# A change to a kernel

A Trainium2 kernel in raw Bass. Each change is traced through the code before it is run; then its result is given, and at the end why.

## The inputs

From the reference program:

~~~python
D_MODEL = 1024
BATCH = 1
SEQ = 256
DEPTH = 2
D_MIX = D_MODEL
D_POOL = D_MIX // 2
POOL_WINDOWS = (2, 4, 8, 16)
N_POOL_GROUPS = len(POOL_WINDOWS)
POOL_GROUP_DIM = D_POOL // N_POOL_GROUPS
D_ATTN = D_MIX - D_POOL
NA_HEAD_DIM = 32
NA_HEADS = D_ATTN // NA_HEAD_DIM
D_IN = D_POOL + 3 * D_ATTN
GRID_W = 64
NA_KH_MAX = 8
NA_KW = 16
D_FF = 4 * D_MODEL
N_EXPERTS = 8
TOP_K = 2
D_FF_EXPERT = (7 * D_MODEL) // 2
MOE_BLOCK = 256
RMS_EPS = 1e-6
N_DENSE = (DEPTH + 1) // 2
N_MOE = DEPTH // 2
kernel_name = 'hybrid_pool_natten_moe_encoder'
_drawn_inputs = setup_inputs
def setup_inputs(seed: int = 0) -> dict:
    key = jax.random.key(seed)
    ks = jax.random.split(key, 17)
    f32 = jnp.float32
    def nrm(k, shape, scale):
        return jax.random.normal(k, shape, f32) * scale
    def gain(k, shape):
        return 1.0 + 0.05 * jax.random.normal(k, shape, f32)
    return {
        'x': nrm(ks[0], (BATCH, SEQ, D_MODEL), 1.0),
        'mix_norm_pre': gain(ks[1], (DEPTH, D_MODEL)),
        'mix_norm_post': gain(ks[2], (DEPTH, D_MODEL)),
        'ffn_norm_pre': gain(ks[3], (DEPTH, D_MODEL)),
        'ffn_norm_post': gain(ks[4], (DEPTH, D_MODEL)),
        'w_in': nrm(ks[5], (DEPTH, D_MODEL, D_IN), D_MODEL ** -0.5),
        'pool_w': nrm(ks[6], (DEPTH, N_POOL_GROUPS, POOL_GROUP_DIM, POOL_GROUP_DIM), POOL_GROUP_DIM ** -0.5),
        'pool_scale': gain(ks[7], (DEPTH, D_POOL)),
        'na_rpb': nrm(ks[8], (DEPTH, NA_HEADS, 2 * NA_KH_MAX - 1, 2 * NA_KW - 1), 0.1),
        'w_out': nrm(ks[9], (DEPTH, D_MIX, D_MODEL), D_MIX ** -0.5),
        'dense_w_gate': nrm(ks[10], (N_DENSE, D_MODEL, D_FF), D_MODEL ** -0.5),
        'dense_w_up': nrm(ks[11], (N_DENSE, D_MODEL, D_FF), D_MODEL ** -0.5),
        'dense_w_down': nrm(ks[12], (N_DENSE, D_FF, D_MODEL), D_FF ** -0.5),
        'moe_router': nrm(ks[13], (N_MOE, D_MODEL, N_EXPERTS), D_MODEL ** -0.5),
        'moe_w_gate': nrm(ks[14], (N_MOE, N_EXPERTS, D_MODEL, D_FF_EXPERT), D_MODEL ** -0.5),
        'moe_w_up': nrm(ks[15], (N_MOE, N_EXPERTS, D_MODEL, D_FF_EXPERT), D_MODEL ** -0.5),
        'moe_w_down': nrm(ks[16], (N_MOE, N_EXPERTS, D_FF_EXPERT, D_MODEL), D_FF_EXPERT ** -0.5),
    }
def setup_inputs(seed=0):
    import zlib
    import numpy as np
    out = dict(_drawn_inputs(seed))
    spreads = {}
    factors = {}
    for name, (base, spread) in spreads.items():
        noise = np.random.default_rng([zlib.crc32(name.encode()), seed]).standard_normal(out[name].shape)
        drawn = base * np.exp(spread * noise) if base else spread * noise
        out[name] = __import__('jax').numpy.asarray(drawn.astype(out[name].dtype))
    for name, factor in factors.items():
        out[name] = (out[name] * factor).astype(out[name].dtype)
    return out
~~~

## The kernel

This version passes the check below. Parts that the changes do not touch are left out, as marked.

~~~python
from contextlib import ExitStack
import concourse.bass as bass
from concourse import mybir
from concourse.alu_op_type import AluOpType as ALU
ACT = mybir.ActivationFunctionType
AX = mybir.AxisListType
F32 = mybir.dt.float32
F32R = mybir.dt.float32r
I32 = mybir.dt.int32
P = 128
D = 1024
DT = D // P
S = 256
NT = S // P
# ... lines 15 to 17 left out
HEADS = 16
HD = 32
ROWS, COLS = 4, 64
QC = 32
WIN = 40
WIN0 = 24
KWIN = 16
RPB_H, RPB_R = 15 * 31, 31
SEEN = 3 * RPB_R + (WIN - 1) + 8 + 1
WORDS = -(-4 * 4 * SEEN // 32) * 32
RW = 3 * RPB_H + SEEN
MASKED = -1e30
EPS = 1e-6
POOL_PAD = 8
FE = 3584
DBLOCKS = 4096 // C4
NE = 8
CAP = 96
PAIR = 64
ITEM_CAP = (CAP, PAIR, CAP, CAP, PAIR, CAP, CAP, PAIR)
ITEM_RANK = (0, 5, 1, 2, 6, 3, 4, 7)
EXTRA = 5
ITEMS = NE + EXTRA
FH = FE // 2
FJ = FH // 4
DJ = D // 4
FT = FH // P
Q = 32
TG = CAP // Q
GROUPS = 8
RING = 3
STAGE = 3
MIX_LOADS = 6
DENSE_LOADS = 3 * DBLOCKS
MOE0 = 2 * MIX_LOADS + DENSE_LOADS
assert 2 * MOE0 % STAGE == 0
UNIT = FE
SLOTS = 12
H_SLOT = 10
EXTRA_SLOTS = 8
def ffn_order(blocks):
    order = [("gate", 0), ("up", 0)]
    for b in range(1, blocks):
        order += [("gate", b), ("down", b - 1), ("up", b)]
    return order + [("down", blocks - 1)]
DENSE = ffn_order(DBLOCKS)
FILL_ENGINE = (0, 1, 0, 0, 0, 1, 0, 1)
FILLS = (FILL_ENGINE.count(0), FILL_ENGINE.count(1))
UNITS = 3 * DT
EXTRA_TURNS = UNITS // EXTRA_SLOTS
HALF_UNITS = DT // 2
BANKS = 2 * TG
PARTS = BANKS - 1
# ... lines 71 to 77 stand in the diff
K_IOTA = 3 * P
K_MASK = K_IOTA + P
K_EDGE = K_MASK + 2 * WIN
K_LT = K_EDGE + 64
K_KEY = K_LT + 64
K_RANK = K_KEY + NE
K_EID = K_RANK + NE
K_CAP = K_EID + NE
K_ZERO = K_CAP + NE
K_EPS = K_ZERO + 2
K_SUM = K_EPS + 1
K_ALL = K_SUM + NE
def mixing_first_load(layer):
    return layer * (MIX_LOADS + DENSE_LOADS)
def hybrid_encoder(nc, x, mix_pre, mix_post, ffn_pre, ffn_post, w_in, pool_w, pool_scale, rpb,
                   w_out, d_gate, d_up, d_down, router, e_gate, e_up, e_down, consts, out):
    with ExitStack() as ctx:
        def sem(name):
            return ctx.enter_context(nc.semaphore(name))
        plan_top = [-(-nc.sbuf_base // 32) * 32]
        def sb(name, shape, dt=F32, over=None, skip=0):
            size = 4
            for n in shape[1:]:
                size *= n
            if over is None:
                at = plan_top[0]
                plan_top[0] += -(-size // 32) * 32
            else:
                at = addr[over] + skip
            addr[name] = at
            return nc.alloc_sbuf_tensor_at(name, shape, dt, offset=at)
        addr = {}
        bias = sb("bias", [P, HEADS * 2 * ROWS * WIN])
        qT = sb("qT", [P, 4, S])
        kT = sb("kT", [P, 4, S])
        vv = sb("vv", [P, NT, C4])
        win_a = sb("win_a", [P, S + 2 * POOL_PAD])
        ring = sb("ring", [P, RING, 8 * C4])
        w_hi = sb("w_hi", [P, STAGE, 8 * C2], F32R)
        w_lo = sb("w_lo", [P, STAGE, 8 * C2], F32R)
        uT = sb("uT", [P, 4, S + 2 * POOL_PAD])
        pt23 = sb("pt23", [P, 2, D])
        h = sb("h", [P, NT, D])
        gpost = sb("gpost", [P, D])
        win_b = sb("win_b", [P, S + 2 * POOL_PAD])
        router_sb = sb("router_sb", [P, DT, Q])
        rows = sb("rows", [8, P])
        cols = sb("cols", [P, 8])
        assert addr["bias"] + 4 * UNIT * H_SLOT <= addr["h"] and addr["win_b"] <= addr["bias"] + 4 * UNIT * (H_SLOT + 1)
        sb("spare", [P, (addr["bias"] + 4 * UNIT * SLOTS - plan_top[0]) // 4])
        hs = sb("hs", [P, NT, D])
        hT_hi = sb("hT_hi", [P, DT, S], F32R)
        hT_lo = sb("hT_lo", [P, DT, S], F32R)
        gpre = sb("gpre", [P, D])
        cst = sb("cst", [P, K_ALL])
        st = sb("st", [P, 64])
        prob = sb("prob", [P, 2, 4, ROWS, COLS])
        poolw = sb("poolw", [P, 4, P])
        ypT_lo = sb("ypT_lo", [P, 4, S], F32R)
        delta = sb("delta", [P, 4, S])
        negmax = sb("negmax", [P, 2, 4])
        sums = sb("sums", [P, 2, 4])
        rinv = sb("rinv", [P, 2, 4])
        rt = sb("rt", [P, 512])
        item_pos = sb("item_pos", [P, NT, ITEMS + 1])
        item_gate = sb("item_gate", [P, NT, ITEMS + 1])
        cur = sb("cur", [P, 3, NT])
        plan = sb("plan", [1, 8], I32)
        order = sb("order", [1, 8], I32)
        assert plan_top[0] <= nc.sbuf_usable_end
        prob_b = sb("prob_b", [P, 2, 4, ROWS, COLS], over="spare")
        assert addr["prob_b"] + 4 * 8 * ROWS * COLS <= addr["hs"]
        pt01 = sb("pt01", [P, 2, D], over="hs")
        assert max(4 * RW, 3 * WORDS) <= 4 * 2 * D
        rwords = [sb("rwords_a", [P, RW], over="pt23"), sb("rwords_b", [P, RW], over="ypT_lo")]
        words0 = [sb(f"words0_{k}", [P, 4 * SEEN], over="pt23", skip=WORDS * k) for k in range(3)]
        words0.append(sb("words0_3", [P, 4 * SEEN], over="ypT_lo"))
        junk = sb("junk", [P, NT, D], over="hT_lo")
        win_c = sb("win_c", [P, S + 2 * POOL_PAD], over="qT")
        win_d = sb("win_d", [P, S + 2 * POOL_PAD], over="qT", skip=2048)
        hT_full = sb("hT_full", [P, DT, S], over="hT_hi")
        lgT = sb("lgT", [P, S], over="poolw", skip=4 * (DT * CAP + TG * DJ))
        ypT_hi = sb("ypT_hi", [P, 4, S], F32R, over="hT_hi")
        yaT_hi = sb("yaT_hi", [P, 4, S], F32R, over="hT_lo")
        yaT_lo = sb("yaT_lo", [P, 4, S], F32R, over="hT_lo", skip=4 * 4 * S)
        dhid_hi = sb("dhid_hi", [P, 4, S], F32R, over="qT")
        dhid_lo = sb("dhid_lo", [P, 4, S], F32R, over="kT")
        dsilu = sb("dsilu", [P, 2, C4], over="vv")
        facc = sb("facc", [P, NT, D], over="prob")
        hid = sb("hid", [P, 2, TG, FJ], over="hT_hi")
        e = hid[:, :, :, :].rearrange("p h s (t r) -> p h s t r", r=Q)
        hidp = sb("hidp", [P, 2, FT, Q], over="hT_hi", skip=4 * 2 * TG * FJ)
        xT = sb("xT", [P, TG, DT, Q], over="poolw")
        y = sb("y", [P, TG, DJ], over="poolw", skip=4 * DT * CAP)
# ... lines 172 to 178 stand in the diff
        iota = cst[:, K_IOTA:K_IOTA + P]
        key_off = cst[:, K_KEY:K_KEY + NE]
        item_rank = cst[:, K_RANK:K_RANK + NE]
        numbers = cst[:, K_EID:K_EID + NE]
        caps = cst[:, K_CAP:K_CAP + NE]
        quad_sum = cst[:, K_SUM:K_SUM + NE]
        mask = cst[:, K_MASK:K_MASK + 2 * WIN].rearrange("p (b j) -> p b j", b=2)
        edge = cst[:, K_EDGE:K_EDGE + 64].rearrange("p (g s e) -> p g s e", g=4, s=2)
        before = cst[:, K_LT:K_LT + 64].rearrange("p (e f) -> p e f", e=NE)
        biasv = bias[:, :].rearrange("p (h b i j) -> p h b i j", h=HEADS, b=2, i=ROWS)
        def query_order(ap):
            v = ap.rearrange("p (r b c) -> p r b c", b=2, r=ROWS)
            a = [list(d) for d in v.ap]
            return bass.AP(v.tensor, v.offset + QC - 1, a[:-1] + [[-1, QC]])
        def token_order(ap):
            v = ap.rearrange("p (n c) -> p n c", c=QC)
            a = [list(d) for d in v.ap]
            return bass.AP(v.tensor, v.offset + QC - 1, a[:-1] + [[-1, QC]])
        def heads_out(part):
            b, m0, m1 = ((0, 0, 4), (1, 0, 2), (1, 2, 4))[part]
            views = [a[:, m0:m1, :].rearrange("p e (r c) -> p (e r) c", r=ROWS)[:, :, QC * b:QC * (b + 1)]
                     for a in (yaT_hi, yaT_lo)]
            return views + [token_order(pd[:, b * C4 + m0 * P:b * C4 + m1 * P])]
        def probs(g):
            return (prob, prob_b)[g // 4][:, g % 2]
        def pt(k):
            t = pt01 if k < 2 else pt23
            return t[:, k % 2, :].rearrange("p (k m q) -> p k m q", k=2, m=4)
        def columns_half(ap, c):
            return ap.rearrange("p (t n) -> p t n", t=DT)[:, :, c * C2:(c + 1) * C2]
        def halves(seq, rows_first):
            out_ = []
            for c in range(2):
                n = 2 * seq + c
                src = ring[:, seq % RING, :]
                hi, lo = w_hi[:, n % STAGE, :], w_lo[:, n % STAGE, :]
                if rows_first:
                    out_.append((src[:, c * 8 * C2:(c + 1) * 8 * C2], hi, lo))
                else:
                    out_.append((columns_half(src, c), hi.rearrange("p (t n) -> p t n", t=DT),
                                 lo.rearrange("p (t n) -> p t n", t=DT)))
            return out_
        def rows_first(seq):
            j = seq % (MIX_LOADS + DENSE_LOADS)
            return 4 <= j < MIX_LOADS or (j >= MIX_LOADS and DENSE[j - MIX_LOADS][0] == "down")
        psum = ctx.enter_context(nc.psum_tensor("psum", [P, 8 * C4], F32))
        pa, pb, pc, pd = (psum[:, 2 * C4 * n:2 * C4 * (n + 1)] for n in range(4))
        half_landed = [sem(f"half_landed{i}") for i in range(2)]
        w_landed = [sem(f"w_landed{i}") for i in range(RING)]
        unit_landed = [sem(f"unit_landed{i}") for i in range(SLOTS)]
        unit_done = sem("unit_done")
# ... lines 230 to 312 left out
        out_landed = sem("out_landed")
        h_parked = sem("h_parked")
        h_back = sem("h_back")
        gpost_back = sem("gpost_back")
        def wait_fill(eng, layer, f):
            n = FILL_ENGINE[f]
            eng.wait_ge((fill_act, fill_dve)[n], FILLS[n] * layer + FILL_ENGINE[:f + 1].count(n))
        def word_buffer(layer, quarter):
            return rwords[quarter % 2] if layer else words0[quarter]
        def load_rwords(eng, layer, quarter):
            n = 4 * layer + quarter
            first = layer * HEADS * RPB_H + 4 * quarter * RPB_H + 7 * RPB_R + RPB_R // 2 - 8
            if layer:
                eng.wait_ge(bias_part, 2 * (n - 1))
            for r in range(ROWS):
                at = first - RPB_R * r - (QC - 1)
                dst = word_buffer(layer, quarter)[QC * r:QC * (r + 1), :]
                if layer:
                    src = bass.AP(rpb.tensor, at, [[1, QC], [1, RW]])
                else:
                    src = bass.AP(rpb.tensor, at, [[1, QC], [RPB_H, 4], [1, SEEN]])
                    dst = dst.rearrange("p (h n) -> p h n", h=4)
                eng.dma_start(dst, src).then_inc(rwords_landed[layer][quarter], 16)
        def window_delta(eng, link, layer, g, bufs):
            w = 2 << g
            src, n = uT[:, g, :], S + 2 * POOL_PAD
            for k in range(g + 1):
                n -= 1 << k
                dst = bufs[k % 2]
                link(eng.tensor_tensor(dst[:, 0:n], src[:, 0:n], src[:, (1 << k):(1 << k) + n], ALU.add))
                src = dst
            at = POOL_PAD - w // 2
            mean = src[:, at:at + S]
            link(eng.tensor_scalar(mean, mean, 1.0 / w, None, ALU.mult))
            ends = bass.AP(src, mean.offset, [list(mean.ap[0]), [S - 8, 2], [1, 8]])
            link(eng.tensor_tensor(ends, ends, edge[:, g], ALU.mult))
            return eng.tensor_tensor(delta[:, g, :], mean, uT[:, g, POOL_PAD:POOL_PAD + S], ALU.subtract)
        MH = 2 * MOE0
        def quad(j):
            return slice(Q * j, Q * (j + 1))
        def bank(half, s):
            return (pa, pb, pc)[s][:, half * C4:half * C4 + FJ]
        def ready_count(i, half, s, groups):
            return i * BANKS + (half * TG + (TG if s == groups - 1 else s + 1))
        def bank_step(s, groups):
            return TG - s if s == groups - 1 else 1
        def bank_count(half, s, groups):
            return half * TG + s + 1 if groups == TG else (1, 3, 5)[2 * half + s]
        def count_step(half, s, groups):
# ... lines 362 to 371 stand in the diff
        down_out = (pd[:, 0:DJ], pd[:, C4:C4 + DJ], pd[:, DJ:2 * DJ])
        comb_out = (pb[:, 0:C4], pb[:, C4:2 * C4], pc[:, 0:C4], pc[:, C4:2 * C4])
        last_out = (pc[:, 0:C4], pc[:, C4:2 * C4], pd[:, 0:C4], pd[:, C4:2 * C4])
        end_out = ((pa[:, 0:DJ], pa[:, C4:C4 + DJ], pb[:, 0:DJ], pb[:, C4:C4 + DJ]),
                   (pc[:, 0:DJ], pc[:, C4:C4 + DJ], pd[:, 0:DJ], pd[:, C4:C4 + DJ]))
        def by_bank(ap):
            return ap.rearrange("p (b n) -> p b n", b=4)
        total = [psum[:, 4 * C4 * t:4 * C4 * (t + 1)].rearrange("p (b n) -> p b n", b=4)[:, :, 0:DJ] for t in range(NT)]
        block = ctx.enter_context(nc.Block())
        @block.sync
        def _(sp):
            sp.dma_start(h[:, :, :], x[0].rearrange("(t p) n -> p t n", p=P)).then_inc(x_landed, 16)
            sp.dma_start(gpre[:, :], mix_pre[0].partition_broadcast(P)).then_inc(gpre0_landed, 16)
            sp.dma_start(ident, consts[:, K_ID:K_ID + P]).then_inc(ident_landed, 16)
            def load(seq, src, tiles):
                if seq >= RING:
                    sp.wait_ge(split_ready, 2 * (seq - RING) + 2)
                dst = ring[:, seq % RING, :].rearrange("p (t n) -> p t n", t=tiles)
                if seq < 2:
                    sp.dma_start(dst[:, :, 0:C2], src[:, :, 0:C2]).then_inc(half_landed[seq], 16)
                    dst, src = dst[:, :, C2:C4], src[:, :, C2:C4]
                if seq == 1:
                    load_rwords(sp, 0, 0)
                sp.dma_start(dst, src).then_inc(w_landed[seq % RING], 16)
                if seq == 0:
                    sp.dma_start(cst[:, P:K_ALL], consts[:, P:K_ALL]).then_inc(cst_landed, 16)
                if seq == 1:
                    load_rwords(sp, 0, 1)
                if seq == 2:
                    load_rwords(sp, 0, 2)
                    load_rwords(sp, 0, 3)
            def by_tile(w):
                return w.rearrange("(t p) n -> p t n", p=P)
            for layer in range(DEPTH):
                s0 = mixing_first_load(layer)
                wi, wo = by_tile(w_in[layer]), by_tile(w_out[layer])
                for j, c in enumerate((1, 2, 3, 0)):
                    load(s0 + j, wi[:, :, c * C4:(c + 1) * C4], DT)
                load(s0 + 4, wo[:, 4:8, :], 4)
                load(s0 + 5, wo[:, 0:4, :], 4)
                if layer == 0:
                    for j, (what, b) in enumerate(DENSE):
                        cut = slice(b * C4, (b + 1) * C4)
                        if what == "down":
                            load(MIX_LOADS + j, by_tile(d_down[0, cut]), 4)
# ... lines 417 to 432 stand in the diff
            sp.wait_ge(delta_dve_ready, DEPTH)
            load_unit(0, zeroth, 1)
            sp.wait_ge(pv_done, GROUPS * DEPTH)
            sp.wait_ge(delta_ready, 3 * DEPTH)
            for u in range(2, 5):
                sp.wait_ge(split_ready, 2 * (MOE0 - 4 + u))
                load_unit(0, zeroth, u)
            for u in range(5, 9):
                sp.wait_ge(half_done, MH - max(7 - u, 0))
                load_unit(0, zeroth, u)
            sp.wait_ge(rms_post, 2 * 3)
            load_unit(0, zeroth, 9)
            sp.wait_ge(h_parked, 16 * NT)
            sp.wait_ge(hs_ready, 2 * 4)
            load_unit(0, zeroth, 10)
            sp.wait_ge(logits_done, 1)
            load_unit(0, zeroth, 11)
            for u in range(SLOTS, UNITS):
                sp.wait_ge(unit_done, TAKEN[u] + 1)
                load_unit(0, zeroth, u)
            sp.wait_ge(order_ready, 1)
# ... lines 454 to 461 stand in the diff
            sp.wait_ge(plan_ready, 1)
            extra = sp.value_load(plan[0:1, 7:8], min_val=0, max_val=EXTRA)
            with sp.Fori(0, EXTRA) as n:
                with sp.If(n < extra):
                    expert = bass.ds(sp.value_load(plan[0:1, bass.ds(n, 1)], min_val=0, max_val=NE - 1), 1)
                    for u in range(UNITS):
                        sp.wait_ge(unit_done, (n + NE) * UNITS + max(u - EXTRA_SLOTS + 1, 0))
                        load_unit(n + NE, expert, u)
            for t in range(NT):
                sp.wait_ge(h_ready, 2 * 3 + t + 1)
                sp.dma_start(out[0, t * P:(t + 1) * P, :], h[:, t, :]).then_inc(out_landed, 16)
            sp.wait_ge(out_landed, 16 * NT)
        @block.gpsimd
        def _(pool):
            steps = [0]
            def link(ins):
                steps[0] += 1
                ins.then_inc(pool_step, 1)
                pool.wait_ge(pool_step, steps[0])
            def load_gpre(n):
                src = (mix_pre if n % 2 == 0 else ffn_pre)[n // 2]
                pool.wait_ge(hs_ready, 2 * n)
                pool.dma_start(gpre[:, :], src.partition_broadcast(P)).then_inc(gpre_landed, 16)
            def load_gpost(n):
                src = (mix_post if n % 2 == 0 else ffn_post)[n // 2]
                if n:
                    pool.wait_ge(h_ready, 2 * n)
                pool.dma_start(gpost[:, :], src.partition_broadcast(P)).then_inc(gpost_landed, 16)
            def build_bias(layer):
                for quarter in range(4):
                    pool.wait_ge(rwords_landed[layer][quarter], 64)
                    for b in range(2):
                        at = word_buffer(layer, quarter)[:, 8 - 8 * b:]
                        words = bass.AP(at.tensor, at.offset,
                                        [list(at.ap[0]), [RPB_H if layer else SEEN, 4], [RPB_R, ROWS], [1, WIN]])
                        m = mask[:, b, :].unsqueeze(1).unsqueeze(1).broadcast_to([P, 4, ROWS, WIN])
                        first = 8 * (quarter // 2) + quarter % 2
                        pool.tensor_tensor(biasv[:, first:first + 7:2, b], words, m, ALU.add).then_inc(bias_part, 1)
                    if layer and quarter < 2:
                        load_rwords(pool, layer, quarter + 2)
            def window_means(layer):
                wait_fill(pool, layer, 6)
                for g in range(3):
                    if g == 2:
                        wait_fill(pool, layer, 7)
                    window_delta(pool, link, layer, g, (win_a, win_b)).then_inc(delta_ready, 1)
                    pool.wait_ge(delta_ready, 3 * layer + g + 1)
            def plan_items():
# ... lines 510 to 621 left out
        def _(pe):
# ... lines 623 to 630 left out
            def open_half(n, dsts, half):
                w = [a.rearrange("p (t n) -> p t n", t=DT) for a in (w_hi[:, half % STAGE, :], w_lo[:, half % STAGE, :])]
                pe.wait_ge(hT_hi_ready, 4 * n + 4)
                for part in range(2):
                    if half == part == 0:
# ... lines 636 to 638 left out
                    for f in range(2):
                        for dt in range(4 * part, 4 * part + 4):
                            mm(dsts[f], w[0][:, dt, f * P:(f + 1) * P], hT_hi[:, dt, :], start=part == f == dt == 0,
                               stop=False, skip_group_check=True)
                for kind, (k, tok) in ((1, (0, hT_lo)), (2, (1, hT_hi))):
                    if kind == 2:
                        pe.wait_ge(split_ready, half + 1)
                    for f in range(2):
                        for dt in range(DT):
                            if kind == 1 and f == 0 and dt % 4 == 0:
                                pe.wait_ge(hT_ready, 4 * n + 3 + dt // 4)
                            ins = mm(dsts[f], w[k][:, dt, f * P:(f + 1) * P], tok[:, dt, :],
                                     start=False, stop=kind == 2 and dt == DT - 1, skip_group_check=True)
# ... lines 652 to 655 left out
            def transposes(n):
                for t in range(NT):
# ... lines 658 to 660 left out
                    for dt in range(DT):
# ... lines 662 to 665 left out
                        ins = pe.transpose(bank[:, dt * P:(dt + 1) * P], hs[:, t, dt * P:(dt + 1) * P], ident)
                        if dt % 4 == 3:
                            ins.then_inc(hs_tp, 1)
            def mixing(layer):
                h0 = 2 * mixing_first_load(layer)
                def fill(f, part):
                    if part == 0 and f >= 2:
                        wait_fill(pe, layer, f - 2)
                    parts = [w.rearrange("p (t n) -> p t n", t=DT) for w in split_half(h0 + f)]
                    dst = pc[:, (f % 2) * C4 + part * C2:(f % 2) * C4 + (part + 1) * C2]
                    for dt in range(DT):
                        tok = (hT_hi[:, dt, :], hT_lo[:, dt, :])
                        if f in (4, 5):
                            still = [a[:, part * P:(part + 1) * P] for a in tok]
                            moving = [w[:, dt, :] for w in parts]
                        else:
                            still = [w[:, dt, part * P:(part + 1) * P] for w in parts]
                            moving = tok
                        ins = product(dst, still, moving, dt == 0, dt == DT - 1)
                    if part == 1:
                        ins.then_inc(half_done, 1)
                def scores(g):
# ... lines 688 to 693 left out
                    for mi in range(2):
                        for ri in range(2):
# ... lines 696 to 699 left out
                            at = ri * C4 + mi * C2
                            ins = mm(pa[:, at:at + ROWS * WIN], q, k, start=True, stop=True)
# ... lines 702 to 765 left out
                for f in range(4):
                    if f == 0:
                        open_half(2 * layer, (pc[:, 0:C2], pc[:, C2:C4]), h0)
                        continue
# ... lines 770 to 800 left out
            def dense():
# ... lines 802 to 822 left out
                for j, (what, b) in enumerate(DENSE):
                    if what == "down" and b == DBLOCKS - 1:
                        last_down(j, b)
                        continue
                    for c in range(2):
                        if what == "down":
                            pe.wait_ge(dhid_ready, 2 * b + c + 1)
                            for t in range(NT):
                                for f in range(2):
                                    for n in range(2):
                                        ins = down(j, b, c, f, t, n)
                        else:
                            parts = [w.rearrange("p (t n) -> p t n", t=DT) for w in split_half(h0 + 2 * j + c)]
                            if b:
                                pe.wait_ge(dsilu_ready if what == "gate" else dprod_ready, 2 * (b - 1) + c + 1)
                            bank = (pc if what == "gate" else pd)[:, c * C4:(c + 1) * C4]
                            if (j, c) == (0, 0):
                                open_half(1, (bank[:, 0:S], bank[:, S:2 * S]), h0)
                                continue
                            for f in range(2):
                                for dt in range(DT):
                                    ins = product(bank[:, f * S:(f + 1) * S], [w[:, dt, f * P:(f + 1) * P] for w in parts],
                                                  (hT_hi[:, dt, :], hT_lo[:, dt, :]), dt == 0, dt == DT - 1)
                        ins.then_inc(half_done, 1)
            def routing():
                pe.wait_ge(router_landed, 16)
                pe.wait_ge(hT_hi_ready, 4 * 3 + 2)
                for half in range(2):
                    if half:
                        pe.wait_ge(hT_ready, 4 * 3 + 2)
                    for j in range(4):
                        dt = 4 * half + j
                        ins = mm(pb[quad(j), 0:S], router_sb[:, dt, :], hT_full[:, dt, :], start=half == 0, stop=half == 1)
                ins.then_inc(logits_done, 1)
                pe.wait_ge(lgT_ready, 1)
                for t in range(NT):
                    ins = mm(pa[:, t * NE:(t + 1) * NE], lgT[:, t * P:(t + 1) * P], quad_sum, start=True, stop=True)
                ins.then_inc(logits_tp, 1)
                pe.wait_ge(sel0_ready, 1)
                sel0 = rt[:, 70:72]
                mm(pa[:, C4:C4 + 1], tri, sel0[:, 0:1], start=True, stop=True)
                mm(pa[:, C4 + 1:C4 + 2], ones, sel0[:, 0:1], start=True, stop=False)
                mm(pa[:, C4 + 1:C4 + 2], tri, sel0[:, 1:2], start=False, stop=True).then_inc(count0_done, 1)
                gather(0, TG)
                pe.wait_ge(sel_ready, 1)
                sel = rt[:, 16:32].rearrange("p (t e) -> p t e", t=NT)
                mm(pb[:, C4:C4 + NE], tri, sel[:, 0], start=True, stop=True)
                mm(pb[:, C4 + NE:C4 + 2 * NE], ones, sel[:, 0], start=True, stop=False)
                mm(pb[:, C4 + NE:C4 + 2 * NE], tri, sel[:, 1], start=False, stop=True)
                mm(pb[:, C4 + 2 * NE:C4 + 3 * NE], ones, sel[:, 0], start=True, stop=False)
                mm(pb[:, C4 + 2 * NE:C4 + 3 * NE], ones, sel[:, 1], start=False, stop=True).then_inc(count_done, 1)
            def gather(i, groups):
                pe.wait_ge(pick_ready, i + 1)
# ... lines 876 to 882 stand in the diff
            def combine(i, groups, outs):
                pe.wait_ge(y_act, i + 1)
                pe.wait_ge(spread_ready, i + 1)
                for t in range(NT):
                    for s in range(groups):
                        for j in range(4):
                            ins = mm(outs[j][:, t * DJ:(t + 1) * DJ], spread[quad(j), t, s, :], y[quad(j), s, :],
                                     start=s == 0, stop=s == groups - 1)
                ins.then_inc(comb_done, 1)
            def combine_end(i, groups):
                pe.wait_ge(y_act, i + 1)
                pe.wait_ge(spread_ready, i + 1)
                for t in range(NT):
                    if t:
                        for j in range(2, 4):
                            mm(end_out[t][j], ident, facc[:, t, j * DJ:(j + 1) * DJ], start=True, stop=False,
                               skip_group_check=True)
                    for s in range(groups):
                        for j in range(4):
                            ins = mm(end_out[t][j], spread[quad(j), t, s, :], y[quad(j), s, :],
                                     start=False, stop=s == groups - 1, skip_group_check=True)
                    ins.then_inc(comb_done, 1)
            def sum_so_far(i):
                pe.wait_ge(facc_done, ends(i))
                for t in range(NT):
                    for j in range(4 - 2 * t):
                        mm(end_out[t][j], ident, facc[:, t, j * DJ:(j + 1) * DJ], start=True, stop=False,
                           skip_group_check=True)
            def turn_picks(i, groups, bank):
                pe.wait_ge(pickw_ready, i + 1)
                for t in range(NT):
                    for s in range(groups):
                        ins = pe.transpose(bank[:, t * C4 + s * P:t * C4 + (s + 1) * P], pickw[:, t, s * P:(s + 1) * P],
                                           ident)
# ... lines 917 to 923 stand in the diff
                        at = half * FH + j * FJ
                        ins = mm(bank(half, s)[quad(j)], xT[:, s, dt, :], w[:, at:at + FJ],
                                 start=dt == 0, stop=dt == DT - 1)
                    return ins
                def project_hidden(half, u, tiles, s):
                    for t in tiles:
                        for j in range(4):
                            at = t * D + j * DJ
                            w = units[unit_slot(i, u + at // UNIT)][:, at % UNIT:at % UNIT + DJ]
                            ins = mm(down_out[s][quad(j)], e[:, half, s, t, :], w, start=half == t == 0 and s != 2,
                                     stop=half == 1 and t == FT - 1, skip_group_check=s == 2)
                    return ins
                if not first:
                    pe.wait_ge(facc_done, ends(i) if extra else i)
                if extra:
                    gather(i, groups)
                pe.wait_ge(x_ready, i + 1)
                for dt in range(DT):
                    landed(dt)
                    for half in range(2):
                        for s in range(groups):
                            if first and dt == 0 and (half, s) == (1, 1):
                                pe.wait_ge(slots_ready, 1)
                            ins = project_tokens(dt, dt, half, s)
                            if dt == DT - 1 and (half, s) != (1, groups - 1):
                                ins.then_inc(gate_done, count_step(half, s, groups))
                    ins.then_inc(unit_done, 1)
                    if last and dt == 1:
                        combine(i - 1, before, last_out)
                    if last and dt == 3:
                        pe.wait_ge(facc_done, i + 1)
                        turn_picks(i, groups, pc)
                for dt in range(DT):
                    u = DT + dt
                    landed(u)
                    for half in range(2):
                        for s in range(groups):
                            if dt == 0:
                                pe.wait_ge(silu_done, ready_count(i, half, s, groups))
                            ins = project_tokens(dt, u, half, s)
                            if dt == DT - 1 and (half, s) != (1, groups - 1):
                                ins.then_inc(up_done, count_step(half, s, groups))
                    ins.then_inc(unit_done, 1)
                if not first:
                    pe.wait_ge(y_act, i)
                for v in range(0, DT, 2):
                    half, u = v // HALF_UNITS, 2 * DT + v
                    h0 = 2 * DT + half * HALF_UNITS
                    row = 7 * (v % HALF_UNITS) // 2
                    landed(u)
                    for s in range(groups):
                        if v % HALF_UNITS == 0:
                            pe.wait_ge(e_ready, ready_count(i, half, s, groups))
                        project_hidden(half, h0, range(row, row + 3), s)
                    if v == HALF_UNITS:
# ... lines 979 to 988 left out
                    ins.then_inc(unit_done, 1)
                    if v == HALF_UNITS and not (last or extra):
# ... lines 991 to 994 left out
                    ins.then_inc(unit_done, 1)
# ... lines 996 to 1008 left out
            for i in range(NE):
                g = [ITEM_CAP[n] // Q for n in (max(i - 1, 0), i)] + [ITEM_CAP[i + 1] // Q if i + 1 < NE else TG]
# ... lines 1011 to 1016 left out
        def _(act):
# ... lines 1018 to 1031 left out
            def root(s):
                return act.activation(s, s, ACT.Sqrt, scale=1.0 / D, bias=st[:, 40:41])
# ... lines 1034 to 1039 left out
            def first_norm():
                act.wait_ge(x_landed, 16)
                for t in range(NT):
                    counts["squares"] += 1
                    act.activation(hs[:, t, :], h[:, t, :], ACT.Square, accum_out=st[:, t:t + 1]).then_inc(squares, 1)
# ... lines 1045 to 1065 left out
            def root_of_sums(c):
                act.wait_ge(squares, counts["squares"])
                return act.activation(st[:, c:c + 1], st[:, c:c + 1], ACT.Sqrt, scale=1.0 / D,
                                      bias=st[:, 16 + c:17 + c])
# ... lines 1070 to 1099 left out
            def mixing(layer):
# ... lines 1101 to 1111 left out
                def exps(g):
                    b = g // 4
                    act.wait_ge(negmax_ready, GROUPS * layer + g + 1)
                    for m in range(4):
                        p = probs(g)[:, m, :, WIN0 * b:WIN0 * b + WIN]
                        ins = act.activation(p, p, ACT.Exp, scale=-1.0, bias=negmax[:, g % 2, m:m + 1],
# ... lines 1118 to 1124 left out
                def heads(part, pairs):
                    act.wait_ge(pv_done, GROUPS * layer + pairs)
                    hi, _, src = heads_out(part)
# ... lines 1128 to 1185 left out
            def expert_item(i, groups, first=False, last=False, extra=False):
                if last:
                    spread_in(i, groups, pc, i)
                for half in range(2):
                    for s in range(groups):
                        if (half, s) == (1, groups - 1):
                            act.wait_ge(unit_done, i * UNITS + DT)
# ... lines 1193 to 1198 left out
                act.wait_ge(unit_done, i * UNITS + UNITS)
# ... lines 1200 to 1216 left out
            for i in range(NE):
                expert_item(i, ITEM_CAP[i] // Q, first=i == 0, last=i == NE - 1)
# ... lines 1219 to 1225 left out
        def _(dve):
# ... lines 1227 to 1238 left out
            def split_part(k, part):
                src, hi, lo = halves(k // 2, rows_first(k // 2))[k % 2]
                if rows_first(k // 2):
                    cut = (slice(None), slice(part * 4 * C2, (part + 1) * 4 * C2))
                else:
                    cut = (slice(None), slice(part * 4, (part + 1) * 4))
                dve.wait_ge(hi_ready, k + 1)
                ins = dve.tensor_tensor(lo[cut], src[cut], hi[cut].bitcast(F32), ALU.subtract)
                if part:
# ... lines 1248 to 1251 left out
            def first_norm():
                dve.wait_ge(gpre0_landed, 16)
                for t in range(NT):
                    dve.wait_ge(rms_pre, t + 1)
                    rms_inverse(t)
                    if t == 0:
                        dve.scalar_tensor_tensor(out=hs[:, t, :], in0=h[:, t, :], scalar=st[:, t:t + 1],
                                                 in1=gpre[:, :], op0=ALU.mult, op1=ALU.mult).then_inc(hs_ready, 1)
                        continue
                    for j in range(2):
                        cut = slice(j * C4, (j + 1) * C4)
                        dve.scalar_tensor_tensor(out=hs[:, t, cut], in0=h[:, t, cut], scalar=st[:, t:t + 1],
                                                 in1=gpre[:, cut], op0=ALU.mult, op1=ALU.mult).then_inc(
                            (hs_half, hs_ready)[j], 1)
                def part(t, k):
# ... lines 1267 to 1269 left out
                def lower(t, k):
                    dve.tensor_tensor(hT_lo[part(t, k)], turned(t, k), hT_hi[part(t, k)].bitcast(F32),
# ... lines 1272 to 1274 left out
                for k in range(2):
                    dve.wait_ge(hs_tp, 2 + k + 1)
                    dve.tensor_copy(hT_hi[part(1, k)], turned(1, k)).then_inc(hT_hi_ready, 1)
# ... lines 1278 to 1281 left out
            def tokens_lo(n, t, k):
                part = (slice(None), slice(4 * k, 4 * k + 4), slice(t * P, (t + 1) * P))
                src = (pc, pd)[t][:, k * C4:(k + 1) * C4].rearrange("p (a n) -> p a n", a=4)
                if n == 3:
                    dve.wait_ge(hs_tp, 4 * n + 2 * t + k + 1)
                    dve.tensor_copy(hT_full[part], src).then_inc(hT_ready, 1)
                    return
                dve.wait_ge(hT_hi_ready, 4 * n + 2 * t + k + 1)
                dve.tensor_tensor(hT_lo[part], src, hT_hi[part].bitcast(F32), ALU.subtract).then_inc(hT_ready, 1)
            def residual_part(t, j, c):
                cut = slice(j * C4, (j + 1) * C4)
                return dve.scalar_tensor_tensor(out=h[:, t, cut], in0=hs[:, t, cut], scalar=st[:, c:c + 1],
# ... lines 1294 to 1297 left out
            def norm_pair(n, value):
                dve.wait_ge(gpost_landed, 16 * (n + 1))
                dve.wait_ge(gpre_landed, 16 * (n + 1))
                for t in range(NT):
                    post, pre = 8 + 2 * n + t, 2 * (n + 1) + t
                    base = 2 + 8 * n + 4 * t
                    for j in range(2):
# ... lines 1305 to 1308 left out
                        ins = dve.tensor_tensor(hs[:, t, cut], (pa, pb)[t][:, cut], gpost[:, cut], ALU.mult)
# ... lines 1310 to 1320 left out
                    for j in range(2):
                        cut = slice(j * C4, (j + 1) * C4)
                        dve.scalar_tensor_tensor(out=hs[:, t, cut], in0=h[:, t, cut], scalar=st[:, pre:pre + 1],
# ... lines 1324 to 1327 left out
            def last_norm(value):
                dve.wait_ge(gpost_back, 16)
                dve.wait_ge(h_back, 16)
                for t in range(NT):
                    dve.wait_ge(comb_done, value + t)
                    dve.tensor_tensor(by_bank(hs[:, t, :]), total[t], by_bank(gpost[:, :]), ALU.mult).then_inc(
                        gained, 1)
                for t in range(NT):
# ... lines 1336 to 1338 left out
                    dve.scalar_tensor_tensor(out=h[:, t, :], in0=hs[:, t, :], scalar=st[:, 14 + t:15 + t],
                                             in1=h[:, t, :], op0=ALU.mult, op1=ALU.add).then_inc(h_ready, 1)
            def mixing(layer):
# ... lines 1342 to 1351 left out
                def add_bias(g):
# ... lines 1353 to 1361 left out
                    bs = bias[:, :].rearrange("p (k m b i j) -> p k m b i j", k=4, m=4, b=2, i=ROWS)[:, g % 4, :, b]
# ... lines 1363 to 1373 left out
                def heads(part):
                    dve.wait_ge(yaT_hi_ready, 3 * layer + part + 1)
                    hi, lo, src = heads_out(part)
# ... lines 1377 to 1475 left out
            def make_pick(i, groups):
                n = Q * groups
# ... lines 1478 to 1480 left out
            def make_picks(i, groups):
                at, nxt = [slice(n, n + 1) if isinstance(n, int) else bass.ds(n, 1) for n in (i, i + 1)]
                dve.tensor_copy(cur[:, 0, :], item_pos[:, :, at].rearrange("p t i -> p (t i)"))
                dve.tensor_copy(cur[:, 1, :], item_gate[:, :, at].rearrange("p t i -> p (t i)"))
                dve.tensor_copy(cur[:, 2, :], item_pos[:, :, nxt].rearrange("p t i -> p (t i)")).then_inc(cur_ready, 1)
                dve.wait_ge(cur_ready, i + 2)
                slot = iota[:, 0:Q * groups].rearrange("p (s r) -> p s r", s=groups).unsqueeze(2).broadcast_to(
                    [P, groups, 4, Q])
                for t in range(NT):
                    ins = dve.tensor_scalar(pickw[:, t, 0:groups * P].rearrange("p (s j r) -> p s j r", j=4, r=Q), slot,
# ... lines 1491 to 1497 left out
            def combined(i, outs):
                dve.wait_ge(comb_done, i + 1)
                dve.wait_ge(facc_done, i + 1)
                for j in range(4):
                    part = facc[:, :, j * DJ:(j + 1) * DJ]
                    ins = dve.tensor_tensor(part, part, outs[j].rearrange("p (t n) -> p t n", t=NT), ALU.add)
# ... lines 1504 to 1508 left out
            def hidden(i, half, s, groups):
# ... lines 1510 to 1515 left out
                if (half, s) == (1, groups - 1):
                    dve.wait_ge(unit_done, i * UNITS + 2 * DT)
# ... lines 1518 to 1563 left out
            for i in range(NE):
                if i == NE - 1:
                    dve.wait_ge(plan_ready, 1)
                expert_item(i, ITEM_CAP[i] // Q, ITEM_CAP[i + 1] // Q if i + 1 < NE else TG, first=i == 0,
# ... lines 1568 to 1576 left out
def shape_constants():
# ... lines 1578 to 1596 left out
    c[:, K_SUM:K_SUM + NE] = (p % Q)[:, None] == e[None, :]
# ... lines 1598 to 1621 left out
~~~

## The check

Each version is built for the chip and then run in the instruction-level simulator with its race detector on. The run must end, and the outputs must be finite and agree with the reference within bounds. A version can fail by a data race, a semaphore race, a deadlock, NaN or inf, wrong values, a read of memory that it has not written, or a refusal by the build. The simulator fills memory that was never written with NaN and refuses most reads of bytes that still belong to an earlier tile.

## Change 1, to the kernel above

~~~diff
--- before.py
+++ after.py
@@ -71,7 +71,10 @@
 N_UNITS = NE * UNITS
 SLOT_OF = [n % SLOTS for n in range(N_UNITS - 2)] + [SLOTS - 1, 0]
 assert N_UNITS % SLOTS == 0 and H_SLOT not in SLOT_OF[N_UNITS - SLOTS + H_SLOT:]
-LOADS = [SLOT_OF[:n].count(SLOT_OF[n]) + 1 for n in range(N_UNITS)]
+PAIRED = range(UNITS, N_UNITS - DT)
+FIRST_OF = [n - n % 2 if n in PAIRED else n for n in range(N_UNITS)]
+SIGNALS = [SLOT_OF[n] if FIRST_OF[n] == n else None for n in range(N_UNITS)]
+LOADS = [SIGNALS[:FIRST_OF[n]].count(SLOT_OF[FIRST_OF[n]]) + 1 for n in range(N_UNITS)]
 TAKEN = [max([m for m in range(n) if SLOT_OF[m] == SLOT_OF[n]], default=-1) for n in range(N_UNITS)]
 assert UNITS % EXTRA_SLOTS == 0 and HALF_UNITS * UNIT == FT * D
 K_ID, K_TRI, K_ONE = 0, P, 2 * P
@@ -172,7 +175,8 @@
         pickw = sb("pickw", [P, NT, TG * P], over="poolw", skip=4 * (DT * CAP + TG * DJ))
         pick = sb("pick", [P, NT, CAP], over="poolw", skip=4 * (DT * CAP + TG * DJ + NT * TG * P))
         spread = sb("spread", [P, NT, TG, P], over="gpre")
-        units = [sb(f"unit{k}", [P, UNIT], over="bias", skip=4 * UNIT * k) for k in range(SLOTS)]
+        slots_all = sb("slots_all", [P, SLOTS * UNIT], over="bias")
+        units = [slots_all[:, k * UNIT:(k + 1) * UNIT] for k in range(SLOTS)]
         ident = cst[:, K_ID:K_ID + P]
         tri = cst[:, K_TRI:K_TRI + P]
         ones = cst[:, K_ONE:K_ONE + P]
@@ -362,10 +366,12 @@
             return 1 if groups == TG or half == s == 0 else 2
         def unit_slot(i, u):
             return SLOT_OF[i * UNITS + u] if isinstance(i, int) else u % EXTRA_SLOTS
+        def signal_slot(i, u):
+            return SLOT_OF[FIRST_OF[i * UNITS + u]] if isinstance(i, int) else u % EXTRA_SLOTS
         def unit_loads(i, u):
             if isinstance(i, int):
                 return LOADS[i * UNITS + u]
-            return (i - NE) * EXTRA_TURNS + (SLOT_OF.count(u % EXTRA_SLOTS) + u // EXTRA_SLOTS + 1)
+            return (i - NE) * EXTRA_TURNS + (SIGNALS.count(u % EXTRA_SLOTS) + u // EXTRA_SLOTS + 1)
         def ends(i):
             return i * 2 - 6
         gather_out = (pa[:, 0:DJ], pa[:, C4:C4 + DJ], pa[:, DJ:2 * DJ])
@@ -417,16 +423,17 @@
                         else:
                             w = d_gate if what == "gate" else d_up
                             load(MIX_LOADS + j, by_tile(w[0])[:, :, cut], DT)
-            def load_unit(i, expert, u):
+            def load_unit(i, expert, u, n=1):
                 part, v = u // DT, u % DT
                 if part == 2:
                     src = e_down[0, expert].rearrange("e (h p t) n -> p (e h) (t n)", h=2, p=P)
                     at = v % HALF_UNITS * UNIT
-                    src = src[:, v // HALF_UNITS, at:at + UNIT]
+                    src = src[:, v // HALF_UNITS, at:at + n * UNIT]
                 else:
-                    src = (e_gate, e_up)[part][0, expert].rearrange("e (t p) n -> p (e t) n", p=P)[:, v, :]
+                    src = (e_gate, e_up)[part][0, expert].rearrange("e (b p w) n -> p (e b) (w n)", p=P, w=2)
+                    src = src[:, v // 2, v % 2 * FE:(v % 2 + n) * FE]
                 slot = unit_slot(i, u)
-                sp.dma_start(units[slot][:, :], src).then_inc(unit_landed[slot], 16)
+                sp.dma_start(slots_all[:, slot * UNIT:(slot + n) * UNIT], src).then_inc(unit_landed[slot], 16)
             zeroth = slice(0, 1)
             sp.wait_ge(scored, GROUPS * DEPTH)
             load_unit(0, zeroth, 0)
@@ -454,8 +461,12 @@
             for i in range(1, NE):
                 expert = bass.ds(sp.value_load(order[0:1, i:i + 1], min_val=0, max_val=NE - 1), 1)
                 for u in range(UNITS):
-                    sp.wait_ge(unit_done, TAKEN[i * UNITS + u] + 1)
-                    load_unit(i, expert, u)
+                    n = i * UNITS + u
+                    if FIRST_OF[n] < n:
+                        continue
+                    count = FIRST_OF[n:n + 2].count(n)
+                    sp.wait_ge(unit_done, max(TAKEN[n:n + count]) + 1)
+                    load_unit(i, expert, u, count)
             sp.wait_ge(unit_done, max(n for n in range(N_UNITS) if SLOT_OF[n] == H_SLOT) + 1)
             sp.dma_start(h[:, :, :], out[0].rearrange("(t p) n -> p t n", p=P)).then_inc(h_back, 16)
             sp.dma_start(gpost[:, :], ffn_post[1].partition_broadcast(P)).then_inc(gpost_back, 16)
@@ -876,7 +887,7 @@
                 for s in range(groups):
                     for t in range(NT):
                         for j in range(4):
-                            blocks = hs[:, t, :].rearrange("p (b j a) -> p b j a", j=4, a=Q)[:, :, j, :]
+                            blocks = hs[:, t, :].rearrange("p (b j a w) -> p b w j a", j=4, a=Q, w=2)[:, :, :, j, :]
                             ins = mm(gather_out[s][quad(j)], pick[:, t, Q * s:Q * (s + 1)], blocks,
                                      start=t == 0, stop=t == NT - 1)
                 ins.then_inc(gather_done, 1)
@@ -917,7 +928,7 @@
                 ins.then_inc(spread_tp, 1)
             def expert_item(i, groups, before, after, first=False, last=False, extra=False):
                 def landed(u):
-                    pe.wait_ge(unit_landed[unit_slot(i, u)], unit_loads(i, u) * 16)
+                    pe.wait_ge(unit_landed[signal_slot(i, u)], unit_loads(i, u) * 16)
                 def project_tokens(dt, u, half, s):
                     w = units[unit_slot(i, u)]
                     for j in range(4):
~~~

### Trace

1. Hunks in order.
 - Constants: adds `PAIRED`, `FIRST_OF`, `SIGNALS`; redefines `LOADS`.
 - Allocation: twelve tensors `unit{k}` become one `slots_all` at the address of `bias`, with `units` as views of it.
 - Counts: adds `signal_slot`; the extra branch of `unit_loads` counts `SIGNALS`.
 - `load_unit`: takes `n` units, reads gate and up rows in the order `(b p w)`, and writes `slots_all`.
 - The expert loop on `sp` loads pairs.
 - `gather` reads `hs` through a new pattern.
 - `landed` waits on the semaphore of `signal_slot`.

2. Constants by hand. `UNITS` is 24 and `N_UNITS` is 192, so `PAIRED` is 24..183. `SLOT_OF` is n % 12 up to n = 189, then 11 and 0. A pair is (24,25), (26,27), ..., (182,183). Could a pair wrap from slot 11 to slot 0? Its first n is even, so its slot is one of 0, 2, ..., 10 and the second lies one slot above. The two irregular entries, 190 and 191, are outside `PAIRED`. Every pair is adjacent in memory.

3. Pairs and expert or part borders. 24 and 8 are even, so no pair crosses a part or an expert. `PAIRED` stops at 192 - 8 = 184, where the last expert's down part starts, and that part stays single.

4. Allocation. `slots_all` has 12 * 3584 * 4 = 172032 bytes per partition from `addr["bias"]`. `spare` is sized to end at `addr["bias"] + 4 * UNIT * SLOTS`, and the old unit 11 ended at the same byte. No new byte is covered. `units[k]` is `slots_all[:, k * UNIT:(k + 1) * UNIT]`, and the printed readers only slice it by `[:, at:at + FJ]` or `[:, at % UNIT:at % UNIT + DJ]`. Written and read under one name, the bytes are the old ones.

5. Source of a gate or up unit. 1024 rows split as `(b p w)` with p=128 and w=2 give b=4, so row = 256b + 2p + w. `(w n)` merges because w steps one row of 3584 elements. `(e b)` merges because 4 * 256 rows are one expert, and e has length 1 for both the static and the `bass.ds` slices. For a single unit v=5: `v // 2` = 2, columns 3584..7168, which is w=1, row 512 + 2p + 1. For a pair at v=6: b=3, columns 0..7168, both w. Unit v therefore holds row 256(v//2) + 2p + v%2 on partition p. Expert 0, the paired experts and the extras all use this layout, since all go through `load_unit`.

6. Does the down part still fit? Its view has 14 * 1024 = 14336 columns, four units. A pair at v=2 reads `at` = 7168 to 14336, and one at v=4 reads the second half's 0 to 7168. `v // HALF_UNITS` is the same for both members, as 4 is even. The order of down rows is unchanged.

7. Size and shape of the destination. A pair writes [128, 7168] fp32, 28672 contiguous bytes per partition on both sides. That is a few descriptors per engine, far from the 65,535 limit, and 128 partitions outermost spray over 16 engines as before.

8. Does the contraction order of the tokens match? Weights for `dt` now carry d = 256(dt//2) + 2p + dt%2. The new `blocks` splits 1024 as `(b j a w)`: d = 256b + 64j + 2a + w = 256b + 2(32j + a) + w. After `[:, :, :, j, :]` the free order is b, w, a, so the output column is (2b + w) * 32 + a. `xT` is [P, TG, DT, Q], where block dt=2b+w of quadrant j becomes partition 32j + a. The copy that turns these 32x32 blocks is left out, but the old pattern, column b*32 + a for d = 128b + 32j + a, shows what it assumes: column block is `dt`, and 32j + a is the partition. With dt=3, j=1, a=4: p=36, token d = 256 + 72 + 1 = 329; weight row = 256 + 72 + 1 = 329. They agree.

9. Is the new moving operand legal? Its pattern is the partition, then [256,4], [1,2], [2,32]: three free dims, 256 elements. The Trainium skill (SBUF page) describes an operand as a start address with step and count pairs in a 4-D layout, partitions from dim 0 alone; dim 0 here steps one row of `hs`, and the later steps stay within row t. The output is still 256 columns of one bank. The old operand was [128,8,32] against the same flat output, so equal rank is not demanded by `mm` here. Its body is left out.

10. Are other readers of `hs` or the gate/up weights still in the old order? The logits in `routing` use `hT_full` and `router_sb`, independent of the new `blocks` order and of the gate/up weights. In the printed code only `project_tokens` reads gate/up units, and only against `xT`. Nothing else mixes the orders.

11. The wait before a pair load. At n=24: `count` = `FIRST_OF[24:26].count(24)` = 2, `TAKEN[24:26]` = 12, 13, so the wait is `unit_done` >= 14, and units 12 and 13 have both been consumed. Middle, n=106 (slots 10, 11): TAKEN 94, 95, wait 96. Last pair, n=182 (slots 2, 3): 170, 171, wait 172. n=183 has FIRST_OF 182 and is skipped. n=184 gives count 1, TAKEN 172. n=190 (slot 11): TAKEN 179, wait 180. n=191 (slot 0): TAKEN 180, wait 181; the slice of one entry gives count 1.

12. Can the stronger wait deadlock? A pair n needs `unit_done` >= n - 10, that is units up to n - 11. PE takes units in order and none of those needs unit n. The queue on `sp` gains nothing else in front. The cycle does not form.

13. Which semaphore does PE wait on? For n=25: `signal_slot` = SLOT_OF[24] = 0, and LOADS[25] = SIGNALS[:24].count(0) + 1 = 3, from loads 0, 12 and 24, so it waits for 48 on `unit_landed[0]`. For n=24 it is the same. The pair at 24 raises slot 0's semaphore to 48. n=183: slot 2, signals at 2, 14, 26, ..., 170 are 15, so load 16, equal to n=182.

14. Odd slots after a long pause. Slot 5 signals at 5, 17 and next at 185: LOADS[185] = 3, wait 48, and its semaphore stood at 32. n=190 on slot 11: signals 11 and 23, so 3. n=191 on slot 0: 0, 12, ..., 180 are 16, so 17. Each equals the number of DMAs really issued with that semaphore.

15. Could two loads share a semaphore in flight? Load 36 raises `unit_landed[0]` after `unit_done` >= 26, and unit 25's work follows PE's wait for 48. The earlier sixteen increments are complete by then. The DMA page warns of exactly such sharing; this chain excludes it. For 185 the predecessor 17 finished long before.

16. The extras. `SIGNALS.count(0)` = 17, `SIGNALS.count(1)` = 2 and `SIGNALS.count(5)` = 3 are the totals issued by the main experts. Extra item 0, u=1 waits for (2 + 1) * 16 and u=9 for 4 * 16. `load_unit(n + NE, expert, u)` has n=1 by default, so each extra signals its own slot. `signal_slot` gives `u % EXTRA_SLOTS`, agreeing with `unit_slot`.

17. Slot 10 and the returning `h`. The last n with slot 10 is 178, loaded with 179. The DMA into `h` waits for `unit_done` >= 179, and unit 178's own wait on `unit_landed[10]` covered the whole pair. The `h` and `gpost` writes stay inside slot 10, by the assert; slot 11's unit 179 is not touched.

18. Weighing. No fault was found. The riskiest new access is the odd half of a pair, such as unit 25 in slot 1, whose own semaphore no longer moves; `pe.wait_ge(unit_landed[signal_slot(i, u)], unit_loads(i, u) * 16)` closes it, and `max(TAKEN[n:n + count]) + 1` closes the overwrite. Left to doubt are the unseen `mm` helper with a three-dim moving operand and unseen uses of `units`. The forecast is a pass.

Verdict before the run: it passes the check (chance of passing: 91 in 100).

### Result

The version passed the check.

## Why change 1 passed

A near version read memory that it had not written, or went out of bounds:

~~~text
RuntimeError: Attempt to read data for sbuf tensor unit0_113 (id: 70) accessed memory that's potentially conflicting with
  - slots_all_112 (line 111, 
~~~

From that version to this one:

~~~diff
--- before.py
+++ after.py
@@ -177,5 +177,5 @@
         spread = sb("spread", [P, NT, TG, P], over="gpre")
         slots_all = sb("slots_all", [P, SLOTS * UNIT], over="bias")
-        units = [sb(f"unit{k}", [P, UNIT], over="bias", skip=4 * UNIT * k) for k in range(SLOTS)]
+        units = [slots_all[:, k * UNIT:(k + 1) * UNIT] for k in range(SLOTS)]
         ident = cst[:, K_ID:K_ID + P]
         tri = cst[:, K_TRI:K_TRI + P]
~~~

The easiest place to break was the name under which the unit bytes are read. `load_unit` writes `slots_all[:, slot * UNIT:(slot + n) * UNIT]`. PE reads `units[unit_slot(i, u)]`, and `units = [slots_all[:, k * UNIT:(k + 1) * UNIT] for k in range(SLOTS)]` makes that a view of the tensor just written.

The near version differs in that line alone. It kept `sb(f"unit{k}", [P, UNIT], over="bias", skip=4 * UNIT * k)`, so the DMA wrote `slots_all` and a reader used a separate tensor at the same address. The message names that pair: a read of `unit0_113`, conflicting with `slots_all_112`. The reading instruction is not named; it is likely the first `project_tokens` matmul on slot 0.

The deciding rule comes from the check and the message: most reads under one tensor of bytes last written under another are refused. Addresses were equal in both versions, so on a chip the near version would read the same bytes (not run).

The values also hold. `"e (b p w) n -> p (e b) (w n)"` puts row 256(v//2) + 2p + v%2 on partition p, and `"p (b j a w) -> p b w j a"` delivers tokens in that same order.

The trace in hindsight. The forecast was right. Step 4 decided it, with "Written and read under one name, the bytes are the old ones"; that is the point on which the near version failed. Step 8 rested on the left-out copy that fills `xT`, and step 9 on the left-out body of `mm`. The pass settles for the simulator that the build takes the three-dim moving operand, that the token order matches, and that no unseen reader of `units` objects; it settles none of this for the chip.

To carry over. When separate tensors over one region are merged so that one DMA can fill several, check that every reader takes a view of the tensor the DMA writes, since the simulator refuses most reads of the same bytes under another tensor's name.
